# A change to a kernel

A Trainium2 kernel in raw Bass. Each change is traced through the code before it is run; then its result is given, and at the end why.

## The inputs

From the reference program:

~~~python
D_MODEL = 1024
BATCH = 1
SEQ = 256
DEPTH = 2
N_MEM = 256
POOL_WINDOWS = (2, 4, 8, 16)
N_POOL_GROUPS = 4
POOL_WIDTH = D_MODEL // 2
POOL_GROUP = POOL_WIDTH // N_POOL_GROUPS
CONV_WIDTH = D_MODEL // 2
CONV_K = 3
N_XHEADS = 4
XHEAD_DIM = D_MODEL // N_XHEADS
D_FF = 2816
N_EXPERTS = 8
TOP_K = 2
D_FF_EXPERT = 3584
EPS = 1e-6
N_DENSE = (DEPTH + 1) // 2
N_MOE = DEPTH // 2
IN_WIDTH = POOL_WIDTH + 3 * CONV_WIDTH + 2 * D_MODEL
kernel_name = "hybrid_pool_shortconv_xattn_moe"
_drawn_inputs = setup_inputs
def setup_inputs(seed: int = 0) -> dict:
    key = jax.random.key(seed)
    ks = jax.random.split(key, 32)
    f32 = jnp.float32
    def nrm(k, shape, fan_in):
        return jax.random.normal(k, shape, f32) * (fan_in ** -0.5)
    def gain(k, shape):
        return 1.0 + 0.05 * jax.random.normal(k, shape, f32)
    return {
        "x": jax.random.normal(ks[0], (BATCH, SEQ, D_MODEL), f32),
        "mem": jax.random.normal(ks[1], (BATCH, N_MEM, D_MODEL), f32),
        "g_mix": gain(ks[2], (DEPTH, D_MODEL)),
        "w_in": nrm(ks[3], (DEPTH, D_MODEL, IN_WIDTH), D_MODEL),
        "w_pool_group": nrm(ks[4], (DEPTH, N_POOL_GROUPS, POOL_GROUP, POOL_GROUP), POOL_GROUP),
        "pool_scale": gain(ks[5], (DEPTH, POOL_WIDTH)),
        "w_pool_out": nrm(ks[6], (DEPTH, POOL_WIDTH, D_MODEL), POOL_WIDTH),
        "conv_w": nrm(ks[7], (DEPTH, CONV_K, CONV_WIDTH), CONV_K),
        "w_conv_out": nrm(ks[8], (DEPTH, CONV_WIDTH, D_MODEL), CONV_WIDTH),
        "w_mix_out": nrm(ks[9], (DEPTH, D_MODEL, D_MODEL), D_MODEL),
        "g_xattn": gain(ks[10], (DEPTH, D_MODEL)),
        "g_mem": gain(ks[11], (DEPTH, D_MODEL)),
        "w_xq": nrm(ks[12], (DEPTH, D_MODEL, D_MODEL), D_MODEL),
        "w_xk": nrm(ks[13], (DEPTH, D_MODEL, D_MODEL), D_MODEL),
        "w_xv": nrm(ks[14], (DEPTH, D_MODEL, D_MODEL), D_MODEL),
        "w_xo": nrm(ks[15], (DEPTH, D_MODEL, D_MODEL), D_MODEL),
        "g_ffn": gain(ks[16], (DEPTH, D_MODEL)),
        "w_ff_gate": nrm(ks[17], (N_DENSE, D_MODEL, D_FF), D_MODEL),
        "w_ff_up": nrm(ks[18], (N_DENSE, D_MODEL, D_FF), D_MODEL),
        "w_ff_down": nrm(ks[19], (N_DENSE, D_FF, D_MODEL), D_FF),
        "w_router": nrm(ks[20], (N_MOE, D_MODEL, N_EXPERTS), D_MODEL),
        "w_e_gate": nrm(ks[21], (N_MOE, N_EXPERTS, D_MODEL, D_FF_EXPERT), D_MODEL),
        "w_e_up": nrm(ks[22], (N_MOE, N_EXPERTS, D_MODEL, D_FF_EXPERT), D_MODEL),
        "w_e_down": nrm(ks[23], (N_MOE, N_EXPERTS, D_FF_EXPERT, D_MODEL), D_FF_EXPERT),
        "g_final": gain(ks[24], (D_MODEL,)),
    }
def setup_inputs(seed=0):
    import zlib
    import numpy as np
    out = dict(_drawn_inputs(seed))
    spreads = {}
    factors = {'g_xattn': 3.273, 'g_mem': 2.887}
    for name, (base, spread) in spreads.items():
        noise = np.random.default_rng([zlib.crc32(name.encode()), seed]).standard_normal(out[name].shape)
        drawn = base * np.exp(spread * noise) if base else spread * noise
        out[name] = __import__('jax').numpy.asarray(drawn.astype(out[name].dtype))
    for name, factor in factors.items():
        out[name] = (out[name] * factor).astype(out[name].dtype)
    return out
~~~

## The kernel

This version passes the check below. Parts that the changes do not touch are left out, as marked.

~~~python
import concourse.bass as bass
from concourse import mybir
F32 = mybir.dt.float32
F32R = mybir.dt.float32r
I32 = mybir.dt.int32
ALU = mybir.AluOpType
ACT = mybir.ActivationFunctionType
AX_X = mybir.AxisListType.X
P = 128
EPS = 1e-6
UNIT = 2048
RAW = 6
SPL = 3
BIG = 3.0e38
def trunk(nc, a, out):
    SEQ, D = a["x"].shape[1:]
    DEPTH = a["w_in"].shape[0]
    NT, KD = SEQ // P, D // P
# ... lines 19 to 21 left out
    NE, DFE = a["w_e_gate"].shape[1], a["w_e_gate"].shape[3]
    NH = 4
    HD = D // NH
    C = 512
    NJ = DFE // C
    BODY = 6 * NJ
    WINDOWS = (2, 4, 8, 16)
    PAD = max(WINDOWS)
# ... lines 30 to 66 left out
    U0 = len(units)
    G_MIX, G_XATTN, G_MEM, G_FFN = (i * DEPTH * KD for i in range(4))
# ... lines 69 to 71 left out
    base = (nc.sbuf_base + 63) // 64 * 64
    at = {"top": base}
    def place(name, shape, dt, where=None):
        size = 4
        for s in shape[1:]:
            size *= s
        if where is None:
            where = at["top"]
            at["top"] += (size + 63) // 64 * 64
        return nc.alloc_sbuf_tensor_at(name, shape, dt, offset=where)
# ... lines 82 to 85 left out
    Ah = place("a_hi", [P, KD, SEQ], F32R)
    Al = place("a_lo", [P, KD, SEQ], F32R)
    Bh = place("b_hi", [P, KD, SEQ], F32R)
    Bl = place("b_lo", [P, KD, SEQ], F32R)
# ... lines 90 to 95 left out
    sc = at["top"]
    at["top"] += 32768
    ident = place("ident", [P, P], F32)
# ... lines 99 to 101 left out
    wrt = place("w_rout", [P, KD, NE], F32)
# ... lines 103 to 113 left out
    xn = place("x_norm", [P, NT, D], F32, sc)
    xm = place("mem_norm", [P, NT, D], F32, sc + 24576)
    rows = place("const_rows", [P, P], F32, sc + 8192)
    cg = place("c_gateT", [P, NG, SEQ], F32, sc)
    bg = place("b_gateT", [P, NG, SEQ], F32, sc + 4096)
    up = place("u_pool_pad", [P, NG, PAD + SEQ], F32, sc + 8192)
    s1 = place("win_sum1", [P, NG, PAD + SEQ], F32, sc + 12544)
    s2 = place("win_sum2", [P, NG, PAD + SEQ], F32, sc + 16896)
    pp = place("pooledT", [P, NG, SEQ], F32, sc + 21248)
    zc = place("conv_in_pad", [P, NG, CK - 1 + SEQ], F32, sc + 25344)
    qT = place("qT", [P, KD, SEQ], F32, sc)
    pr = place("probs", [P, NH, NT, SEQ], F32, sc + 8192)
    pT = place("probsT", [P, NH, NT, SEQ], F32, sc + 16384)
    Fh = place("ff_hi", [P, FT, SEQ], F32R, sc)
# ... lines 128 to 134 stand in the diff
        t = place(name, shape, dt, m0 + moe.off)
        n = 4
        for s in shape[1:]:
            n *= s
        moe.off += (n + 63) // 64 * 64
# ... lines 140 to 146 stand in the diff
    tri = moe("strict_upper", [P, P], F32)
    ones = moe("ones", [P, P], F32)
# ... lines 149 to 157 stand in the diff
    nvis = moe("n_visits", [P, 2], I32)
    aTh = [Mh[:, 2 * i:2 * i + 2, :].rearrange("p a b -> p (a b)").rearrange("p (f c) -> p f c", c=P) for i in range(2)]
# ... lines 160 to 167 stand in the diff
        hi_ready lo_ready unit_used sumsq_ready rstd_ready xn_ready tp_done hi_evac h_ready pads_ready u_ready b_ready
# ... lines 169 to 175 stand in the diff
    with contextlib.ExitStack() as ctx:
        ctx.enter_context(nc.sbuf_tensor("arena", [P, arena_size // 4], F32))
        ps = ctx.enter_context(nc.psum_tensor("ps", [P, 8, 512], F32))
# ... lines 179 to 181 left out
        tp_free = [ctx.enter_context(nc.semaphore(f"tp_free{i}")) for i in range(2)]
        def pair(c):
            b = 2 * (c % 3)
            return ps[:, b:b + 2, :].rearrange("p a b -> p (a b)")
        def tiles_of(c, n=4):
            return pair(c)[:, 0:n * SEQ].rearrange("p (d t) -> p d t", t=SEQ)
        def bank(b):
            return ps[:, b, :]
# ... lines 190 to 209 left out
        def u_free(c):
            return c // 3 + 1
        with nc.Block() as block:
            @block.sync
            def _(sp):
# ... lines 215 to 227 left out
                sp.dma_start(wrt[:], a["w_router"][0].rearrange("(k p) e -> p k e", p=P)).then_inc(s["wrt_loaded"], 16)
                for u in range(4, U0):
                    if u == q_start[0] + 4:
                        sp.wait_ge(s["merged_ready"], 2)
# ... lines 232 to 235 left out
                sp.wait_ge(s["merged_ready"], 2 * DEPTH)
                sp.dma_start(gbc[:], a["g_ffn"][1:2, :].broadcast_to([P, D])).then_inc(s["gbc_loaded"], 16)
                def load_expert_unit(i, e, v):
# ... lines 239 to 241 left out
                    if w == "down":
                        src = a["w_e_down"][0][bass.ds(e, 1), (j * 4 + part * 2) * P:(j * 4 + part * 2 + 2) * P, :]
                        dst = t[:, :].rearrange("p (k n) -> p k n", k=2)
                    else:
                        src = a["w_e_" + w][0][bass.ds(e, 1), part * C:(part + 1) * C, j * C:(j + 1) * C]
                        dst = t[:, :].rearrange("p (k n) -> p k n", k=4)
                    sp.wait_ge(s["lo_ready"], v * BODY + (u - RAW + 1))
                    sp.dma_start(dst, src.rearrange("e (k p) n -> p (e k) n", p=P)).then_inc(raw_loaded[u % RAW], 16)
# ... lines 250 to 252 left out
                sp.wait_ge(s["visits_ready"], 1)
                visits = sp.value_load(nvis[0:1, 0:1], min_val=NE, max_val=2 * NE)
# ... lines 255 to 261 left out
            def _(pool):
                chain = [0]
                def link(ins):
                    chain[0] += 1
                    ins.then_inc(s["pool_chain"], 1)
                    pool.wait_ge(s["pool_chain"], chain[0])
                link(pool.memset(ident[:], 0.0))
                link(pool.affine_select(out=ident[:], in_=ident[:], compare_op=ALU.not_equal, fill=1.0, base=0,
                                        pattern=[[-1, P]], channel_multiplier=1))
# ... lines 271 to 275 left out
                pool.memset(rows[ROWS // 32 * 32:, :], 0.0).then_inc(s["setup_done"], 1)
                def root(n, parts):
                    pool.wait_ge(s["sumsq_ready"], parts)
                    link(pool.tensor_tensor(sst[:, n, 0, :], ss[:, n, 0, :], ss[:, n, 1, :], ALU.add))
                    link(pool.tensor_scalar(sst[:, n, 1, :], sst[:, n, 0, :], 1.0 / D, EPS, ALU.mult, ALU.add))
                    pool.tensor_tensor(rstd[:, n, :], sst[:, n, 1, :], mhalf[:], ALU.pow).then_inc(s["rstd_ready"], 1)
                def pads(u_first):
                    pool.wait_ge(s["unit_used"], u_first + 1)
# ... lines 284 to 287 left out
                pads(z_start[0])
                for n in range(2, 6):
                    root(n, 4 * n + 4)
# ... lines 291 to 305 stand in the diff
                def copy(dst, src, scale=1.0):
                    return act.activation(dst, src, ACT.Copy, scale=scale)
                def split_to(u):
                    while p.u <= min(u, U0 - 1):
                        n = p.u
                        act.wait_ge(raw_loaded[n % RAW], 16 * (n // RAW + 1))
                        if n >= SPL:
                            act.wait_ge(s["unit_used"], n - SPL + 1)
                        size = units[n][2] * units[n][4]
                        copy(whi[n % SPL][:, 0:size], raw[n % RAW][:, 0:size]).then_inc(s["hi_ready"], 1)
                        p.u += 1
                def sumsq(src, junk, c):
                    for t in range(NT):
                        act.activation(junk[:, t, c * C:(c + 1) * C], src[:, t, c * C:(c + 1) * C], ACT.Square,
                                       accum_out=ss[:, p.n, c, t:t + 1]).then_inc(s["sumsq_ready"], 1)
                def x_sumsq():
                    for c in range(2):
                        n = p.c - 2 + c
# ... lines 324 to 339 stand in the diff
                    act.wait_ge(s["unit_used"], ue + 1)
                mem_junk = Bl[:, :, :].rearrange("p a b -> p (a b)").rearrange("p (t d) -> p t d", t=NT)
                rows_src = [("g_mix", G_MIX), ("g_xattn", G_XATTN), ("g_mem", G_MEM), ("g_ffn", G_FFN)]
                for n, r in rows_src:
                    act.dma_start(rows[r:r + DEPTH * KD, :], a[n].rearrange("l (k p) -> (l k) p", p=P)
                                  ).then_inc(s["const_loaded"], 16)
                act.wait_ge(s["setup_done"], 1)
# ... lines 347 to 360 left out
                copy(cT[:], bank(7)[:, 0:ROWS]).then_inc(s["consts_used"], 1)
# ... lines 362 to 364 left out
                for c in range(2):
                    chunk_in(ue)
                    copy(kT[:, 4 * c:4 * c + 4, :], tiles_of(p.c)).then_inc(pair_free[p.c % 3], 1)
# ... lines 368 to 371 left out
                copy(cols(vv, 0), pair(p.c).rearrange("p (t n) -> p t n", t=NT)).then_inc(pair_free[p.c % 3], 1)
                p.c += 1
                for l in range(DEPTH):
                    ue += 2
                    chunk_in(ue)
                    copy(up[:, :, PAD:], tiles_of(p.c)).then_inc(pair_free[p.c % 3], 1)
# ... lines 378 to 380 left out
                    copy(cg[:, :, :], tiles_of(p.c)).then_inc(pair_free[p.c % 3], 1)
# ... lines 382 to 384 left out
                    copy(bg[:, :, :], tiles_of(p.c)).then_inc(pair_free[p.c % 3], 1)
# ... lines 386 to 428 left out
                    for h in range(NH):
                        act.wait_ge(s["max_ready"], NH * l + h + 1)
                        src = bank(2 * ((p.c + h // 2) % 3) + h % 2).rearrange("p (t m) -> p t m", t=NT)
# ... lines 432 to 436 left out
                    def probs_t(h):
                        act.wait_ge(s["tp_done"], p.q + 1)
                        copy(pT[:, h, :, :], bank(6 + p.q % 2).rearrange("p (m t) -> p m t", m=NT)
                             ).then_inc(tp_free[p.q % 2], 1)
                        p.q += 1
                    def o_hi(h):
                        act.wait_ge(s["o_done"], NH * l + h + 1)
                        src = bank(2 * ((p.c + h // 2) % 3) + h % 2).rearrange("p (d t) -> p d t", d=2)
                        copy(Ah[:, 2 * h:2 * h + 2, :], src).then_inc(s["hi_evac"], 1)
# ... lines 446 to 463 left out
                    if l == 0:
                        for c in range(2):
                            ue += 2
                            chunk_in(ue)
                            copy(kT[:, 4 * c:4 * c + 4, :], tiles_of(p.c)).then_inc(pair_free[p.c % 3], 1)
                            p.c += 1
                        evac_norm(Ah, G_FFN)
                        for f in range(2):
                            for i, (c0, n) in enumerate(FCH):
# ... lines 473 to 480 left out
                                act.wait_ge(pair_free[(p.c - 1) % 3], u_free(p.c - 1))
                                copy(Fh[:, 4 * i:4 * i + nf, :], st2[i % 2][:, 0:nf, :]).then_inc(s["hi_evac"], 1)
# ... lines 483 to 487 left out
                        ue += 2
                        chunk_in(ue)
                        copy(cols(vv, 0), pair(p.c).rearrange("p (t n) -> p t n", t=NT)).then_inc(pair_free[p.c % 3], 1)
# ... lines 491 to 502 stand in the diff
                    act.wait_ge(s["unit_used"], v * BODY + (u - SPL + 1))
                    copy(whi[u % SPL][:], raw[u % RAW][:]).then_inc(s["hi_ready"], 1)
                def gathered_hi(n):
                    act.wait_ge(s["g_done"], n)
                    copy(heh, ps[:, 2:4, :].rearrange("p a (k c) -> p (a k) c", c=P)).then_inc(s["hehi_ready"], 1)
# ... lines 508 to 523 stand in the diff
                                if j:
                                    act.wait_ge(s["act_ready"], v * NJ + j)
                                act.activation(silu_t[:], bank(2 * (j % 2)), ACT.Silu).then_inc(s["silu_ready"], 1)
# ... lines 527 to 533 stand in the diff
                chain = [0]
                def link(ins):
                    chain[0] += 1
                    ins.then_inc(s["dve_chain"], 1)
                    dve.wait_ge(s["dve_chain"], chain[0])
                def split_to(u):
                    while p.u <= min(u, U0 - 1):
# ... lines 541 to 543 left out
                        dve.tensor_tensor(wlo[n % SPL][:, 0:size], raw[n % RAW][:, 0:size],
                                          whi[n % SPL][:, 0:size].bitcast(F32), ALU.subtract).then_inc(s["lo_ready"], 1)
                        p.u += 1
                def minus(dst, src, hi):
                    return dve.tensor_tensor(dst, src, hi.bitcast(F32), ALU.subtract)
                def hi_wait():
                    p.h += 1
                    dve.wait_ge(s["hi_evac"], p.h)
                def normalize(src, dst):
                    dve.wait_ge(s["rstd_ready"], p.n + 1)
                    for t in range(NT):
                        dve.tensor_scalar(dst[:, t, :], src[:, t, :], rstd[:, p.n, t:t + 1], None, ALU.mult
                                          ).then_inc(s["xn_ready"], 1)
                    p.n += 1
                def evac_norm(dst, hi, row):
                    for kk in range(KD // 2):
                        hi_wait()
                        src = bank(6 + p.q % 2).rearrange("p (k t) -> p k t", k=2)
                        for k in range(2):
                            n = 2 * kk + k
                            ins = dve.scalar_tensor_tensor(out=dst[:, n, :], in0=src[:, k, :],
                                                           scalar=cT[:, row + n:row + n + 1],
                                                           in1=hi[:, n, :].bitcast(F32), op0=ALU.mult, op1=ALU.subtract)
                        ins.then_inc(tp_free[p.q % 2], 1)
                        p.q += 1
                def x_add(ue):
                    split_to(ue + 2)
                    dve.wait_ge(s["unit_used"], ue + 1)
# ... lines 572 to 577 left out
                def free(c):
                    return pair_free[c % 3]
                dve.wait_ge(s["setup_done"], 1)
# ... lines 581 to 593 left out
                for l in range(DEPTH):
# ... lines 595 to 605 left out
                    for g, w in enumerate(WINDOWS):
                        src = (s1, s2)[g % 2]
                        last = dve.scalar_tensor_tensor(out=pp[:, g, :], in0=src[:, g, PAD:], scalar=1.0 / w,
# ... lines 609 to 612 left out
                    for g in range(NG):
                        src = (s1, s2)[g % 2]
                        last = dve.tensor_tensor(pp[:, g, 0:PAD], src[:, g, PAD:2 * PAD], inv[:, g, :], ALU.mult)
# ... lines 616 to 628 left out
                    for j in range(CK):
                        for g in range(NG):
                            r = R_CONV + (l * CK + j) * NG + g
                            w = cT[:, r:r + 1]
                            if j == 0:
                                last = dve.tensor_scalar(cg[:, g, :], zc[:, g, 0:SEQ], w, None, ALU.mult)
                            else:
                                last = dve.scalar_tensor_tensor(out=cg[:, g, :], in0=zc[:, g, j:j + SEQ], scalar=w,
# ... lines 637 to 683 left out
                    for h in range(NH):
                        dve.wait_ge(s["scores_done"], NH * l + h + 1)
                        src = bank(2 * ((p.c + h // 2) % 3) + h % 2).rearrange("p (t m) -> p t m", t=NT)
# ... lines 687 to 699 left out
                    for h in range(NH):
                        hi_wait()
                        src = bank(2 * ((p.c + h // 2) % 3) + h % 2).rearrange("p (d t) -> p d t", d=2)
# ... lines 703 to 717 left out
                    if l == 0:
# ... lines 719 to 723 left out
                        for f in range(2):
                            for i, (c0, n) in enumerate(FCH):
# ... lines 726 to 730 left out
                                dve.wait_ge(free(p.c), u_free(p.c))
                                p.c += 1
                                dve.wait_ge(s["unit_used"], ue + 1)
                                t_ = st2[i % 2][:, 0:nf, :]
                                ins = dve.tensor_tensor(t_, t_, tiles_of(p.c, nf), ALU.mult)
                                ins.then_inc(free(p.c), 1)
                                hi_wait()
                                minus(Fl[:, 4 * i:4 * i + nf, :], t_, Fh[:, 4 * i:4 * i + nf, :]).then_inc(s["ff_ready"], 1)
# ... lines 739 to 741 left out
                                x_add(ue)
                        normalize(x, xn)
                        ue += 2
# ... lines 745 to 762 stand in the diff
                    link(last)
                    link(dve.tensor_reduce(r[:], tmp[:], AX_X, ALU.max))
                    for t in range(NT):
# ... lines 766 to 798 stand in the diff
                    ins.then_inc(s["s_ready"], 1)
                def gathered_lo(n):
                    dve.wait_ge(s["hehi_ready"], n)
                    minus(hel, ps[:, 2:4, :].rearrange("p a (k c) -> p (a k) c", c=P), heh).then_inc(s["he_ready"], 1)
                def expert_lo(i, v):
                    u = U0 + i
                    dve.wait_ge(s["hi_ready"], v * BODY + (u + 1))
                    minus(wlo[u % SPL][:], raw[u % RAW][:], whi[u % SPL][:]).then_inc(s["lo_ready"], 1)
                def act_lo(j, v):
                    dve.wait_ge(s["acthi_ready"], v * NJ + (j + 1))
                    minus(aTl[j % 2], bank(6).rearrange("p (f c) -> p f c", c=P), aTh[j % 2]).then_inc(s["actT_ready"], 1)
                def add_piece(n, v):
                    dve.wait_ge(s["sc_done"], v * 4 + (n + 1))
# ... lines 812 to 828 stand in the diff
                            if i == gu_start(j) + 5:
                                dve.wait_ge(s["unit_used"], v * BODY + (U0 + gu_start(j) + 4))
                                dve.wait_ge(s["silu_ready"], v * NJ + (j + 1))
                                dve.tensor_tensor(act_t[:], silu_t[:], bank(2 * (j % 2) + 1), ALU.mult
# ... lines 833 to 840 left out
                        if i == gu_start(3) + 5:
                            dve.wait_ge(s["ts_done"], v + 1)
                            dve.tensor_copy(ST[:], bank(7)[:, 0:SEQ])
# ... lines 844 to 850 stand in the diff
                PASSES = ((0, 0), (0, 1), (1, 0))
                def take_pair():
                    if p.c >= 3:
# ... lines 854 to 856 left out
                def chunk_t(n_units, xs, ready):
                    take_pair()
                    o = tiles_of(p.c)
                    for j in range(n_units):
# ... lines 861 to 863 left out
                        for k in range(nk):
                            ready(k0 + k)
                            for d in range(nn // P):
                                for n, (wi, xi) in enumerate(PASSES):
                                    first = j == 0 and k == 0 and n == 0
                                    last = j == n_units - 1 and k == nk - 1 and n == 2
                                    ins = pe.matmul(o[:, d, :], w[wi][:, k, d * P:(d + 1) * P], xs[xi][:, k0 + k, :],
                                                    start=first and d % 2 == 0, stop=last, skip_group_check=True)
                        ins.then_inc(s["unit_used"], 1)
                        p.u += 1
                    p.c += 1
                def chunk_n(n_units, xs, ready):
                    take_pair()
                    o = pair(p.c).rearrange("p (t n) -> p t n", t=NT)
                    for j in range(n_units):
# ... lines 879 to 888 left out
                        ins.then_inc(s["unit_used"], 1)
                        p.u += 1
                    p.c += 1
                def once(sem, value_of):
                    seen = [0]
                    def ready(k):
                        v = value_of(k)
                        if v > seen[0]:
                            pe.wait_ge(sem, v)
                            seen[0] = v
# ... lines 899 to 901 left out
                def take_bank():
                    if tpn[p.q % 2]:
                        pe.wait_ge(tp_free[p.q % 2], tpn[p.q % 2])
# ... lines 905 to 919 left out
                def normed(q0):
                    seen = set()
                    def ready(k):
                        q = q0 + k // 2
                        if q not in seen:
                            seen.add(q)
                            pe.wait_ge(tp_free[q % 2], q // 2 + 1)
# ... lines 927 to 934 left out
                ready = normed(q_mem)
# ... lines 936 to 940 left out
                for l in range(DEPTH):
                    ready = normed(q_h)
# ... lines 943 to 960 left out
                    ready = once(s["merged_ready"], lambda k: 2 * l + k // 4 + 1)
# ... lines 962 to 966 left out
                    ready = normed(q_h)
# ... lines 968 to 991 left out
                    def head_out(h):
# ... lines 993 to 995 left out
                        pe.wait_ge(tp_free[q % 2], q // 2 + 1)
# ... lines 997 to 1012 left out
                    def ready(k):
                        h = k // 2
                        if h not in seen:
                            seen.add(h)
                            c = c_o + h // 2
                            if h % 2:
                                pe.wait_ge(pair_free[c % 3], u_free(c))
                            else:
                                pe.wait_ge(s["o_ready"], NH // 2 * l + h // 2 + 1)
# ... lines 1022 to 1026 left out
                    if l == 0:
                        transposes(xm, 2, 4)
                        ready = normed(q_mem)
# ... lines 1030 to 1033 left out
                        ready = normed(q_h)
                        for f in range(2):
                            for i in range(len(FCH)):
                                chunk_t(2, XA, ready)
                                chunk_t(2, XA, already)
                            ready = already
# ... lines 1040 to 1043 left out
                        q_h = p.q
                        transposes(xn, 0, KD // 2)
                    else:
                        ready = normed(p.q)
# ... lines 1048 to 1082 stand in the diff
                        u = U0 + gu_start(j) + first + part
                        pe.wait_ge(s["lo_ready"], v * BODY + (u + 1))
                        w = [t[u % SPL][:, :].rearrange("p (k n) -> p k n", k=4) for t in (whi, wlo)]
                        for k in range(4):
                            for n, (wi, xi) in enumerate(PASSES):
                                ins = pe.matmul(o, (heh, hel)[xi][:, 4 * part + k, :], w[wi][:, k, :],
                                                start=part == 0 and k == 0 and n == 0,
                                                stop=part == 1 and k == 3 and n == 2)
                        ins.then_inc(s["unit_used"], 1)
# ... lines 1092 to 1098 left out
                def down(j, i0, v):
                    pe.wait_ge(s["actT_ready"], v * NJ + (j + 1))
                    for part in range(2):
                        u = U0 + i0 + part
                        pe.wait_ge(s["lo_ready"], v * BODY + (u + 1))
                        w = [t[u % SPL][:, :].rearrange("p (k n) -> p k n", k=2) for t in (whi, wlo)]
                        for k in range(2):
                            f = 2 * part + k
                            for c in range(2):
                                for n, (wi, xi) in enumerate(PASSES):
                                    ins = pe.matmul(bank(4 + c), (aTh, aTl)[xi][j % 2][:, f, :],
                                                    w[wi][:, k, c * C:(c + 1) * C],
                                                    start=j == 0 and f == 0 and n == 0,
                                                    stop=j == NJ - 1 and f == 3 and n == 2)
                        ins.then_inc(s["unit_used"], 1)
                def scatter(n, v):
                    t, c = n // 2, n % 2
                    for m, y in enumerate((yh, yl)):
# ... lines 1117 to 1125 stand in the diff
                        if j == 0:
                            pe.wait_ge(s["he_ready"], v + 1)
                        gate_up(j, 0, bank(2 * (j % 2)), v)
                        if j:
                            act_t_(j - 1, v)
                        gate_up(j, 2, bank(2 * (j % 2) + 1), v)
                        if j == 0:
                            pe.wait_ge(s["y_ready"], v + 1)
                            scatter(0, v)
                            scatter(1, v)
                        elif j < 3:
                            pe.wait_ge(s["xadd_done"], v * 4 + (j + 1))
                            scatter(j + 1, v)
# ... lines 1139 to 1147 stand in the diff
                            down(j - 1, gu_start(j) + 4, v)
                    act_t_(NJ - 1, v)
                    gather(v + 2)
                    down(NJ - 1, BODY - 2, v)
        with nc.Block() as block:
            @block.scalar
            def _(act):
                act.activation(yh, ps[:, 4:6, :].rearrange("p a b -> p (a b)"), ACT.Copy, scale=gc[:, 0:1]
# ... lines 1156 to 1161 left out
            def _(dve):
                dve.wait_ge(s["tail_y"], 1)
                dve.scalar_tensor_tensor(out=yl, in0=ps[:, 4:6, :].rearrange("p a b -> p (a b)"), scalar=gc[:, 0:1],
                                         in1=yh.bitcast(F32), op0=ALU.mult, op1=ALU.subtract).then_inc(s["tail_yl"], 1)
                for n in range(4):
                    dve.wait_ge(s["tail_sc"], n + 1)
                    xs = x[:, n // 2, n % 2 * C:(n % 2 + 1) * C]
                    dve.tensor_tensor(xs, xs, bank(n), ALU.add).then_inc(s["tail_x"], 1)
                dve.wait_ge(s["tail_r"], 2)
                dve.wait_ge(s["gfin_loaded"], 16)
                for t in range(NT):
                    dve.scalar_tensor_tensor(out=hg[:, t, :], in0=x[:, t, :], scalar=rstd[:, 8, t:t + 1], in1=gbc[:],
                                             op0=ALU.mult, op1=ALU.mult).then_inc(s["tail_o"], 1)
# ... lines 1175 to 1191 left out
            def _(sp):
                for t in range(NT):
                    sp.wait_ge(s["tail_o"], t + 1)
                    sp.dma_start(out[0, t * P:(t + 1) * P, :], hg[:, t, :]).then_inc(s["stored"], 16)
# ... lines 1196 to 1211 left out
~~~

## The check

Each version is built for the chip and then run in the instruction-level simulator with its race detector on. The run must end, and the outputs must be finite and agree with the reference within bounds. A version can fail by a data race, a semaphore race, a deadlock, NaN or inf, wrong values, a read of memory that it has not written, or a refusal by the build. The simulator fills memory that was never written with NaN and refuses most reads of bytes that still belong to an earlier tile.

## Change 1, to the kernel above

~~~diff
--- before.py
+++ after.py
@@ -128,7 +128,6 @@
     Fl = place("ff_lo", [P, FT, SEQ], F32R, sc + FT * SEQ * 4)
     st2 = [place(f"ff_tmp{i}", [P, 4, SEQ], F32, sc + 22528 + 4096 * i) for i in range(2)]
     hg = place("h_tok", [P, NT, D], F32, sc + 8192)
-    hTf = place("hT_full", [P, KD, SEQ], F32, sc + 16384)
     gbc = place("g_rows", [P, D], F32, sc + 24576)
     m0 = moe_top
     def moe(name, shape, dt):
@@ -140,7 +139,7 @@
         assert moe.off <= 16384
         return t
     moe.off = 0
-    S = moe("sel_tok", [P, NT, P], F32R)
+    S = moe("sel_tok", [P, NT, P], F32)
     ST = moe("sel_slot", [P, SEQ], F32R)
     gc = moe("gate_slot", [P, 1], F32)
     iota = moe("iota_slots", [P, P], F32)
@@ -149,9 +148,10 @@
     silu_t = moe("silu_tmp", [P, C], F32)
     act_t = moe("act_tok", [P, C], F32)
     rev = moe("rev_index", [P, NT, NE], F32)
-    lg = moe("logits", [P, NT, NE], F32)
     rt = [moe(f"route{i}", [P, NT, NE], F32) for i in range(6)]
     rc = [moe(f"route_c{i}", [P, NT], F32) for i in range(8)]
+    wrh = moe("w_rout_hi", [P, KD, NE], F32R)
+    wrl = moe("w_rout_lo", [P, KD, NE], F32R)
     posm = moe("rank", [P, NT, 2 * NE + 1], F32)
     gate2 = moe("gate", [P, NT, 2 * NE], F32)
     cnt = moe("count", [P, 2], F32)
@@ -160,8 +160,6 @@
     aTl = [Ml[:, 2 * i:2 * i + 2, :].rearrange("p a b -> p (a b)").rearrange("p (f c) -> p f c", c=P) for i in range(2)]
     yh = Mh[:, 4:8, :].rearrange("p a b -> p (a b)")
     yl = Ml[:, 4:8, :].rearrange("p a b -> p (a b)")
-    hth = Bh[:, :, :].rearrange("p a b -> p (a b)").rearrange("p (t d) -> p t d", t=NT)
-    htl = Bl[:, :, :].rearrange("p a b -> p (a b)").rearrange("p (t d) -> p t d", t=NT)
     heh = Ah[:, 0:4, :].rearrange("p a b -> p (a b)").rearrange("p (k c) -> p k c", c=P)
     hel = Al[:, 0:4, :].rearrange("p a b -> p (a b)").rearrange("p (k c) -> p k c", c=P)
     names = """const_loaded mem_loaded x_loaded wpg_loaded wrt_loaded gbc_loaded setup_done consts_done consts_used
@@ -169,7 +167,7 @@
         pooled_ready group_done yp_ready conv_ready yc_ready gate_ready merged_f merged_ready x_ready kv_ready q_ready
         scores_done max_ready exp_done probs_ready pT_ready o_done o_ready silu_done ff_act ff_ready mixer_read
         attn_done act_chain dve_chain pool_chain
-        hT_ready hg_ready hgh_ready htok_ready logits_done sel_ready rank_done exp2_done visits_ready zero_done
+        wrh_ready wrl_ready hg_ready logits_done hot_ready gate2_ready sel_ready rank_done exp2_done visits_ready zero_done
         t_done g_done sc_done ts_done silu_ready acthi_ready hehi_ready yhi_ready act_ready actT_ready he_ready y_ready
         xadd_done st_ready s_ready tail_y tail_yl tail_sc tail_x tail_ss tail_r tail_o gfin_loaded stored""".split()
     import contextlib
@@ -291,15 +289,21 @@
                 pads(z_start[1])
                 root(6, 28)
                 pool.wait_ge(s["merged_ready"], 2 * DEPTH)
-                link(pool.iota(iota[:, :], pattern=[[1, P]], base=0, channel_multiplier=0,
+                link(pool.iota(iota[:, :], pattern=[[1, P]], base=1, channel_multiplier=0,
                                allow_small_or_imprecise_dtypes=True))
                 link(pool.iota(rev[:, :, :], pattern=[[0, NT], [-1, NE]], base=NE, channel_multiplier=0,
                                allow_small_or_imprecise_dtypes=True))
                 link(pool.memset(ones[:], 1.0))
                 link(pool.affine_select(out=tri[:], in_=ones[:], compare_op=ALU.is_gt, fill=0.0, base=0,
                                         pattern=[[1, P]], channel_multiplier=-1))
-                pool.memset(posm[:, :, 2 * NE:2 * NE + 1], -1000.0).then_inc(s["setup_done"], 1)
+                pool.memset(ST[:].bitcast(F32), 0.0)
+                pool.memset(gc[:], 0.0)
+                pool.memset(posm[:, :, 2 * NE:2 * NE + 1], -1.0).then_inc(s["setup_done"], 1)
                 root(7, 32)
+                pool.wait_ge(s["gbc_loaded"], 16)
+                for t in range(NT):
+                    pool.wait_ge(s["xn_ready"], 2 * 7 + t + 1)
+                    pool.tensor_tensor(hg[:, t, :], xn[:, t, :], gbc[:, :], ALU.mult).then_inc(s["hg_ready"], 1)
             @block.scalar
             def _(act):
                 p = At()
@@ -324,16 +328,13 @@
                         act.wait_ge(pair_free[n % 3], u_free(n))
                         sumsq(x, xn, c)
                     p.n += 1
-                def evac_norm(dst, row, full=False):
+                def evac_norm(dst, row):
                     for kk in range(KD // 2):
                         act.wait_ge(s["tp_done"], p.q + 1)
                         src = bank(6 + p.q % 2).rearrange("p (k t) -> p k t", k=2)
                         for k in range(2):
                             ins = copy(dst[:, 2 * kk + k, :], src[:, k, :], cT[:, row + 2 * kk + k:row + 2 * kk + k + 1])
-                        if full:
-                            ins.then_inc(tp_free[p.q % 2], 1)
-                        else:
-                            ins.then_inc(s["hi_evac"], 1)
+                        ins.then_inc(s["hi_evac"], 1)
                         p.q += 1
                 def chunk_in(ue):
                     split_to(ue + 2)
@@ -491,12 +492,10 @@
                         p.c += 1
                         evac_norm(Ah, G_MIX + KD)
                     else:
-                        evac_norm(hTf, G_FFN + KD, full=True)
-                for t in range(NT):
-                    act.wait_ge(s["hg_ready"], t + 1)
-                    copy(hth[:, t, :], hg[:, t, :]).then_inc(s["hgh_ready"], 1)
-                act.wait_ge(s["sel_ready"], 1)
-                act.activation(rc[3][:], rc[2][:], ACT.Exp).then_inc(s["exp2_done"], 1)
+                        act.wait_ge(s["wrt_loaded"], 16)
+                        act.wait_ge(s["merged_ready"], 2 * DEPTH)
+                        copy(wrh[:], wrt[:]).then_inc(s["wrh_ready"], 1)
+                        evac_norm(Ah, G_FFN + KD)
                 def expert_hi(i, v):
                     u = U0 + i
                     act.wait_ge(raw_loaded[u % RAW], v * (16 * BODY // RAW) + 16 * (u // RAW + 1))
@@ -508,16 +507,11 @@
                 def act_hi(j, v):
                     act.wait_ge(s["t_done"], v * NJ + (j + 1))
                     copy(aTh[j % 2], bank(6).rearrange("p (f c) -> p f c", c=P)).then_inc(s["acthi_ready"], 1)
-                gathered_hi(1)
-                act.wait_ge(s["visits_ready"], 1)
-                visits = act.value_load(nvis[0:1, 0:1], min_val=NE, max_val=2 * NE)
-                act.wait_ge(s["zero_done"], 1)
-                with act.Fori(0, visits) as v:
-                    for i in range(BODY):
+                def visit(v, more):
+                    act.wait_ge(s["unit_used"], v * BODY + U0)
+                    copy(yh, ps[:, 4:6, :].rearrange("p a b -> p (a b)"), gc[:, 0:1]).then_inc(s["yhi_ready"], 1)
+                    for i in range(2, BODY):
                         expert_hi(i, v)
-                        if i == 1:
-                            act.wait_ge(s["unit_used"], v * BODY + U0)
-                            copy(yh, ps[:, 4:6, :].rearrange("p a b -> p (a b)"), gc[:, 0:1]).then_inc(s["yhi_ready"], 1)
                         for j in range(NJ):
                             if i == gu_start(j) + 3:
                                 act.wait_ge(s["unit_used"], v * BODY + (U0 + gu_start(j) + 2))
@@ -527,7 +521,21 @@
                                 if j:
                                     act_hi(j - 1, v)
                     act_hi(NJ - 1, v)
-                    gathered_hi(v + 2)
+                    if more:
+                        expert_hi(BODY, v)
+                        gathered_hi(v + 2)
+                        expert_hi(BODY + 1, v)
+                expert_hi(0, 0)
+                act.wait_ge(s["sel_ready"], 1)
+                act.activation(rc[3][:], rc[2][:], ACT.Exp).then_inc(s["exp2_done"], 1)
+                expert_hi(1, 0)
+                gathered_hi(1)
+                act.wait_ge(s["zero_done"], 1)
+                act.wait_ge(s["visits_ready"], 1)
+                last_visit = act.value_load(nvis[0:1, 1:2], min_val=NE - 1, max_val=2 * NE - 1)
+                with act.Fori(0, last_visit) as v:
+                    visit(v, True)
+                visit(last_visit, False)
             @block.vector
             def _(dve):
                 p = At()
@@ -745,18 +753,17 @@
                         split_to(ue + 2)
                         p.c += 1
                         evac_norm(Al, Ah, G_MIX + KD)
-                dve.wait_ge(s["gbc_loaded"], 16)
-                dve.wait_ge(s["xn_ready"], 2 * p.n)
-                for t in range(NT):
-                    dve.tensor_tensor(hg[:, t, :], xn[:, t, :], gbc[:, :], ALU.mult).then_inc(s["hg_ready"], 1)
-                for t in range(NT):
-                    dve.wait_ge(s["hgh_ready"], t + 1)
-                    minus(htl[:, t, :], hg[:, t, :], hth[:, t, :]).then_inc(s["htok_ready"], 1)
                 dve.wait_ge(s["setup_done"], 2)
+                dve.wait_ge(s["wrh_ready"], 1)
+                minus(wrl[:], wrt[:], wrh[:]).then_inc(s["wrl_ready"], 1)
+                for c in range(p.c - 3, p.c):
+                    dve.wait_ge(free(c), u_free(c))
+                dve.memset(ps[:, 4:6, :], 0.0).then_inc(s["zero_done"], 1)
+                evac_norm(Al, Ah, G_FFN + KD)
                 dve.wait_ge(s["logits_done"], 1)
-                link(dve.tensor_copy(lg[:], bank(0)[:, 0:NT * NE].rearrange("p (t e) -> p t e", t=NT)))
+                lg = ps[:, 0:2, 0:NE]
                 def first_max(src, top, hot, tmp, r):
-                    link(dve.tensor_reduce(top[:], src[:], AX_X, ALU.max))
+                    link(dve.tensor_reduce(top[:], src, AX_X, ALU.max))
                     for t in range(NT):
                         last = dve.scalar_tensor_tensor(out=tmp[:, t, :], in0=src[:, t, :], scalar=top[:, t:t + 1],
                                                         in1=rev[:, t, :], op0=ALU.is_equal, op1=ALU.mult)
@@ -766,33 +773,10 @@
                         last = dve.tensor_scalar(hot[:, t, :], rev[:, t, :], r[:, t:t + 1], None, ALU.is_equal)
                     link(last)
                 first_max(lg, rc[0], rt[0], rt[1], rc[4])
-                link(dve.scalar_tensor_tensor(out=rt[2][:], in0=rt[0][:], scalar=-BIG, in1=lg[:], op0=ALU.mult, op1=ALU.add))
-                first_max(rt[2], rc[1], rt[3], rt[1], rc[5])
-                link(dve.tensor_tensor(rt[4][:], rt[0][:], rt[3][:], ALU.add))
+                link(dve.scalar_tensor_tensor(out=rt[2][:], in0=rt[0][:], scalar=-BIG, in1=lg, op0=ALU.mult, op1=ALU.add))
+                first_max(rt[2][:], rc[1], rt[3], rt[1], rc[5])
+                dve.tensor_tensor(rt[4][:], rt[0][:], rt[3][:], ALU.add).then_inc(s["hot_ready"], 1)
                 dve.tensor_tensor(rc[2][:], rc[1][:], rc[0][:], ALU.subtract).then_inc(s["sel_ready"], 1)
-                dve.wait_ge(s["exp2_done"], 1)
-                link(dve.tensor_scalar(rc[4][:], rc[3][:], 1.0, None, ALU.add))
-                link(dve.reciprocal(rc[5][:], rc[4][:]))
-                link(dve.tensor_tensor(rc[6][:], rc[3][:], rc[5][:], ALU.mult))
-                for t in range(NT):
-                    last = dve.tensor_scalar(rt[5][:, t, :], rt[3][:, t, :], rc[6][:, t:t + 1], None, ALU.mult)
-                link(last)
-                for t in range(NT):
-                    last = dve.scalar_tensor_tensor(out=gate2[:, t, 0:NE], in0=rt[0][:, t, :], scalar=rc[5][:, t:t + 1],
-                                                    in1=rt[5][:, t, :], op0=ALU.mult, op1=ALU.add)
-                link(last)
-                link(dve.tensor_copy(gate2[:, :, NE:2 * NE], gate2[:, :, 0:NE]))
-                dve.wait_ge(s["rank_done"], 1)
-                rk = bank(1)[:, 0:NT * NE].rearrange("p (t e) -> p t e", t=NT)
-                link(dve.scalar_tensor_tensor(out=rt[1][:], in0=rk, scalar=1.0, in1=rt[4][:], op0=ALU.add, op1=ALU.mult))
-                link(dve.tensor_scalar(posm[:, :, 0:NE], rt[1][:], -1.0, None, ALU.add))
-                link(dve.tensor_scalar(posm[:, :, NE:2 * NE], rt[1][:], -1.0 - P, None, ALU.add))
-                link(dve.tensor_reduce(cnt[:, 0:1], bank(1)[:, NT * NE:(NT + 1) * NE], AX_X, ALU.max))
-                link(dve.tensor_scalar(cnt[:, 1:2], cnt[:, 0:1], float(P), float(NE), ALU.is_gt, ALU.mult))
-                link(dve.tensor_scalar(nvis[:, 0:1], cnt[:, 1:2], float(NE), None, ALU.add))
-                link(dve.tensor_scalar(nvis[:, 1:2], cnt[:, 0:1], float(P), 1.0, ALU.is_gt, ALU.add))
-                dve.memset(ST[:].bitcast(F32), 0.0)
-                dve.memset(gc[:], 0.0).then_inc(s["visits_ready"], 1)
                 def select(col):
                     for t in range(NT):
                         ins = dve.tensor_scalar(S[:, t, :], iota[:], posm[:, t, col], None, ALU.is_equal)
@@ -812,17 +796,13 @@
                     t, c = n // 2, n % 2
                     xs = x[:, t, c * C:(c + 1) * C]
                     dve.tensor_tensor(xs, xs, bank(6 if n == 0 else 7), ALU.add).then_inc(s["xadd_done"], 1)
-                select(slice(0, 1))
-                gathered_lo(1)
-                visits = dve.value_load(nvis[0:1, 0:1], min_val=NE, max_val=2 * NE)
-                with dve.Fori(0, visits) as v:
-                    for i in range(BODY):
+                def visit(v, more):
+                    dve.wait_ge(s["yhi_ready"], v + 1)
+                    dve.scalar_tensor_tensor(out=yl, in0=ps[:, 4:6, :].rearrange("p a b -> p (a b)"),
+                                             scalar=gc[:, 0:1], in1=yh.bitcast(F32), op0=ALU.mult,
+                                             op1=ALU.subtract).then_inc(s["y_ready"], 1)
+                    for i in range(2, BODY):
                         expert_lo(i, v)
-                        if i == 1:
-                            dve.wait_ge(s["yhi_ready"], v + 1)
-                            dve.scalar_tensor_tensor(out=yl, in0=ps[:, 4:6, :].rearrange("p a b -> p (a b)"),
-                                                     scalar=gc[:, 0:1], in1=yh.bitcast(F32), op0=ALU.mult,
-                                                     op1=ALU.subtract).then_inc(s["y_ready"], 1)
                         for j in range(NJ):
                             if j and i == gu_start(j) + 3:
                                 act_lo(j - 1, v)
@@ -844,7 +824,40 @@
                             dve.tensor_copy(gc[:], bank(7)[:, SEQ:SEQ + 1]).then_inc(s["st_ready"], 1)
                             select(bass.ds(v + 1, 1))
                     act_lo(NJ - 1, v)
-                    gathered_lo(v + 2)
+                    if more:
+                        expert_lo(BODY, v)
+                        gathered_lo(v + 2)
+                        expert_lo(BODY + 1, v)
+                expert_lo(0, 0)
+                dve.wait_ge(s["rank_done"], 1)
+                rk = bank(2)[:, 0:NT * NE].rearrange("p (t e) -> p t e", t=NT)
+                link(dve.scalar_tensor_tensor(out=posm[:, :, 0:NE], in0=rk, scalar=1.0, in1=rt[4][:], op0=ALU.add,
+                                              op1=ALU.mult))
+                select(slice(0, 1))
+                dve.tensor_scalar(posm[:, :, NE:2 * NE], posm[:, :, 0:NE], -float(P), None, ALU.add)
+                link(dve.tensor_reduce(cnt[:, 0:1], bank(2)[:, NT * NE:(NT + 1) * NE], AX_X, ALU.max))
+                link(dve.tensor_scalar(cnt[:, 1:2], cnt[:, 0:1], float(P), float(NE), ALU.is_gt, ALU.mult))
+                dve.tensor_scalar(nvis[:, 0:1], cnt[:, 1:2], float(NE), None, ALU.add)
+                dve.tensor_scalar(nvis[:, 1:2], cnt[:, 1:2], float(NE - 1), None, ALU.add).then_inc(s["visits_ready"], 1)
+                dve.wait_ge(s["exp2_done"], 1)
+                link(dve.tensor_scalar(rc[4][:], rc[3][:], 1.0, None, ALU.add))
+                link(dve.reciprocal(rc[5][:], rc[4][:]))
+                link(dve.tensor_tensor(rc[6][:], rc[3][:], rc[5][:], ALU.mult))
+                for t in range(NT):
+                    last = dve.tensor_scalar(rt[5][:, t, :], rt[3][:, t, :], rc[6][:, t:t + 1], None, ALU.mult)
+                link(last)
+                for t in range(NT):
+                    last = dve.scalar_tensor_tensor(out=gate2[:, t, 0:NE], in0=rt[0][:, t, :], scalar=rc[5][:, t:t + 1],
+                                                    in1=rt[5][:, t, :], op0=ALU.mult, op1=ALU.add)
+                link(last)
+                dve.tensor_copy(gate2[:, :, NE:2 * NE], gate2[:, :, 0:NE]).then_inc(s["gate2_ready"], 1)
+                expert_lo(1, 0)
+                gathered_lo(1)
+                dve.wait_ge(s["visits_ready"], 1)
+                last_visit = dve.value_load(nvis[0:1, 1:2], min_val=NE - 1, max_val=2 * NE - 1)
+                with dve.Fori(0, last_visit) as v:
+                    visit(v, True)
+                visit(last_visit, False)
             @block.tensor
             def _(pe):
                 p = At()
@@ -1048,35 +1061,29 @@
                         transposes(xn, 0, KD // 2)
                 for c in range(p.c - 3, p.c):
                     pe.wait_ge(pair_free[c % 3], c // 3 + 1)
-                pe.wait_ge(s["wrt_loaded"], 16)
-                for t in range(NT):
-                    for k in range(KD):
-                        if t == 0:
-                            ready(k)
-                        ins = pe.matmul(bank(0)[:, t * NE:(t + 1) * NE], hTf[:, k, t * P:(t + 1) * P], wrt[:, k, :],
-                                        start=k == 0, stop=k == KD - 1)
+                pe.wait_ge(s["wrl_ready"], 1)
+                for k in range(KD):
+                    ready(k)
+                    for t in range(NT):
+                        for n, (wi, xi) in enumerate(PASSES):
+                            ins = pe.matmul(bank(t)[:, 0:NE], (Ah, Al)[xi][:, k, t * P:(t + 1) * P],
+                                            (wrh, wrl)[wi][:, k, :], start=k == 0 and n == 0,
+                                            stop=k == KD - 1 and n == 2)
                 ins.then_inc(s["logits_done"], 1)
-                pe.wait_ge(s["sel_ready"], 1)
+                pe.wait_ge(s["hot_ready"], 1)
                 sel = rt[4]
-                pe.matmul(bank(1)[:, 0:NE], tri[:], sel[:, 0, :], start=True, stop=True)
-                pe.matmul(bank(1)[:, NE:2 * NE], ones[:], sel[:, 0, :], start=True, stop=False)
-                pe.matmul(bank(1)[:, NE:2 * NE], tri[:], sel[:, 1, :], start=False, stop=True)
-                pe.matmul(bank(1)[:, 2 * NE:3 * NE], ones[:], sel[:, 0, :], start=True, stop=False)
-                pe.matmul(bank(1)[:, 2 * NE:3 * NE], ones[:], sel[:, 1, :], start=False, stop=True
+                pe.matmul(bank(2)[:, 0:NE], tri[:], sel[:, 0, :], start=True, stop=True)
+                pe.matmul(bank(2)[:, NE:2 * NE], ones[:], sel[:, 0, :], start=True, stop=False)
+                pe.matmul(bank(2)[:, NE:2 * NE], tri[:], sel[:, 1, :], start=False, stop=True)
+                pe.matmul(bank(2)[:, 2 * NE:3 * NE], ones[:], sel[:, 0, :], start=True, stop=False)
+                pe.matmul(bank(2)[:, 2 * NE:3 * NE], ones[:], sel[:, 1, :], start=False, stop=True
                           ).then_inc(s["rank_done"], 1)
-                pe.wait_ge(s["visits_ready"], 1)
-                for b in (4, 5):
-                    for n in range(2):
-                        ins = pe.matmul(bank(b)[:, n * SEQ:(n + 1) * SEQ], ST[:, 0:P], ST[:, :], start=True, stop=True)
-                ins.then_inc(s["zero_done"], 1)
                 def gather(n):
                     pe.wait_ge(s["s_ready"], n)
                     for k in range(KD):
                         o = bank(2 + k // 4)[:, (k % 4) * P:(k % 4 + 1) * P]
                         for t in range(NT):
-                            for m, h in enumerate((hth, htl)):
-                                ins = pe.matmul(o, h[:, t, k * P:(k + 1) * P], S[:, t, :], start=t == 0 and m == 0,
-                                                stop=t == NT - 1 and m == 1)
+                            ins = pe.matmul(o, hg[:, t, k * P:(k + 1) * P], S[:, t, :], start=t == 0, stop=t == NT - 1)
                     ins.then_inc(s["g_done"], 1)
                 def gate_up(j, first, o, v):
                     for part in range(2):
@@ -1117,9 +1124,11 @@
                         ins = pe.matmul(bank(6 if n == 0 else 7), ST[:, t * P:(t + 1) * P], y[:, c * C:(c + 1) * C],
                                         start=m == 0, stop=m == 1)
                     ins.then_inc(s["sc_done"], 1)
-                for t in range(NT):
-                    pe.wait_ge(s["htok_ready"], t + 1)
+                pe.wait_ge(s["hg_ready"], NT)
                 gather(1)
+                pe.wait_ge(s["zero_done"], 1)
+                pe.wait_ge(s["gate2_ready"], 1)
+                pe.wait_ge(s["visits_ready"], 1)
                 visits = pe.value_load(nvis[0:1, 0:1], min_val=NE, max_val=2 * NE)
                 with pe.Fori(0, visits) as v:
                     for j in range(NJ):
@@ -1139,9 +1148,9 @@
                         elif j == 3:
                             pe.wait_ge(s["xadd_done"], v * 4 + 4)
                             for t in range(NT):
-                                pe.transpose(bank(7)[:, t * P:(t + 1) * P], S[:, t, :].bitcast(F32), ident[:])
+                                pe.transpose(bank(7)[:, t * P:(t + 1) * P], S[:, t, :], ident[:])
                             for t in range(NT):
-                                ins = pe.matmul(bank(7)[:, SEQ:SEQ + 1], S[:, t, :].bitcast(F32),
+                                ins = pe.matmul(bank(7)[:, SEQ:SEQ + 1], S[:, t, :],
                                                 gate2[:, t, bass.ds(v, 1)], start=t == 0, stop=t == NT - 1)
                             ins.then_inc(s["ts_done"], 1)
                         if j:
~~~

### Trace

1. Hunks in order.
- `hTf` is removed. `S` becomes F32. `lg` leaves SBUF, and `wrh`, `wrl` [P,8,8] F32R enter the moe area.
- The `hth`/`htl` aliases of Bh/Bl go. Semaphores `hT/hgh/htok_ready` go, and `wrh/wrl/hot/gate2_ready` come.
- Pool: iota base 1, memsets of ST and gc, posm column 16 set to -1, and hg computed on Pool.
- Act: `evac_norm` loses `full`; wrh is copied and Ah evacuated; the loop becomes `visit`, with units 0 and 1 of the next visit moved ahead and the last visit peeled.
- DVE: wrl, a memset of banks 4-5, Al evacuation, and lg read from banks 0-1. The rank comes from bank 2, select is moved ahead of the counts, and the gates move after them.
- PE: split logits in banks 0 and 1, rank in bank 2, no zero matmuls, and an F32 gather into banks 2-3.

2. Does the moe area fit 16384? Sizes: S 1024, ST 1024, gc 64, iota, tri and ones 1536, silu and act 4096, rev 64, rt 384, rc 512, wrh and wrl 512, posm 192, gate2 128, cnt 64, nvis 64. That is 9664 bytes, so the assert holds. The start `moe_top` is not printed. Every early writer there (Pool, Act) waits `merged_ready` 2*DEPTH first, as Pool did before.

3. Do the new index values agree? posm[0:8] = (rank+1)*sel: 1..256 for selected tokens, 0 otherwise. iota runs 1..128, so 0 matches nothing. Columns 8..15 subtract 128, giving 1..128 for the second slot and otherwise at most 0. Column 16 is -1. The last select uses column v+1, at most 16, inside 17 columns. The values are right.

4. Pool hg: gbc_loaded 16, then xn_ready 15 and 16. DVE's old wait was 2*p.n = 16 with p.n = 8, so norm 7 produces 15 and 16. hg occupies sc+8192..16384, xn sc..8192, gbc sc+24576, all disjoint. The old use of the hg bytes, `pr`, ended in PE transposes before the x that this norm reads. PE waits `hg_ready` NT = 2. Ordered.

5. Ah and Al: Act writes Ah after `tp_done` and increments `hi_evac`. DVE waits `hi_wait()`, writes Al and increments tp_free. PE's `normed` waits tp_free, which covers both. Ah's earlier readers on PE are matmuls issued before the transposes. Later `heh` overwrites Ah after g_done 1, which follows the logits on PE. wrl waits wrh_ready, and PE waits wrl_ready. Act's wait on wrt_loaded replaces PE's. Closed.

6. Zero of banks 4-5: DVE waits the last three `free(c)` at u_free(c), so PE chunks there are evacuated. PE's next write to banks 4-5 is `down`, after zero_done. Act's yh copy follows zero_done, and gc was memset by Pool before setup_done 2, for which DVE waited before zero_done. The first `down` matmul has start=True, so stale written-bits do not matter there. Closed.

7. lg = `ps[:, 0:2, 0:NE]`, read by tensor_reduce and scalar_tensor_tensor, with the other tensor (`rev` or `rt[0]`) in SBUF. The Trainium skill's PSUM page allows VectorE one PSUM tensor input, and each of these has one. The logits use a separate bank per t, so interleaving t within k with start at k==0, n==0 does not clear the other group. PE writes next to bank 2, and only after hot_ready, which follows the last linked read of lg. Clean.

8. Next, the prefetch across visits. Act, unit BODY = 42: waits unit_used v*42+U0+40, meaning units 0..39 of the visit are used. PE reaches that before its last `down`. Unit 43 waits U0+41, satisfied by the first half of `down(NJ-1, BODY-2)`, which needs actT_ready 7, given earlier by act_lo(6). gather(v+2) precedes that down, and its s_ready comes from the select in gu_start(3)+5. No cycle. 42 is divisible by 3 and 6, so slots repeat. For v=0, units 0 and 1 precede the loop; the peeled visit with v=last has more=False. Counts agree: hi_ready and lo_ready per visit are 42. SP still loads by the nvis[0,0] count, guarded by lo_ready. nvis[0,1] is 7 or 15, inside its bounds.

9. Rank and first gather share bank 2; who orders them? PE writes the rank in bank(2) columns 0..23 and increments rank_done. DVE then runs:
 - `posm[:, :, 0:NE]` from rk (columns 0..15), linked;
 - `select(slice(0, 1))`, whose last instruction does `ins.then_inc(s["s_ready"], 1)`, so s_ready = 1;
 - `dve.tensor_scalar(posm[:, :, NE:2 * NE], ...)`;
 - `link(dve.tensor_reduce(cnt[:, 0:1], bank(2)[:, NT * NE:(NT + 1) * NE], AX_X, ALU.max))`, reading bank 2, columns 16..23.

 PE after rank: `pe.wait_ge(s["hg_ready"], NT)`, then `gather(1)`, which waits `s_ready` 1 and nothing else. For k = 0, `o = bank(2 + 0)[:, 0:P]`, columns 0..127 of bank 2, start=True. Its write covers columns 16..23.

10. Does another wait stand between? PE's waits on zero_done, gate2_ready and visits_ready all come after `gather(1)`. hg_ready comes from Pool, which waits only for gbc and xn_ready, both ahead of the routing. s_ready is raised two DVE instructions before the reduce. Nothing orders the reduce before the gather. In the old code the whole of routing, the cnt reduce included, preceded select, and the rank sat in bank 1, which gather does not write. The new order exposes it: the same bytes, and the same bank and quadrants. The PSUM page also makes a TensorE write with a VectorE read of one bank and quadrant a collision error. If the gather wins, cnt holds activations instead of the token count, and nvis may be wrong as well.

11. Remaining places. The S transposes and the gc matmul are now F32 against F32 `ident` and gate2, legal pairs; gate2 is covered by gate2_ready. The first gather is F32 by F32, with each column group run start to stop before the next. rt[4] is read by DVE after rank_done, which follows hot_ready. For nvis, every printed value_load waits visits_ready, attached to the later of the two writes. The exp needs sel_ready, then raises exp2_done; Act's expert_hi(0,0) ahead of it waits only on raw and unit_used. No hang found.

12. Weighing: one fault, present on every schedule as an unordered pair: the DVE tensor_reduce of bank 2 against the PE gather(1) write of bank 2. The detector should meet it before any output is compared. Wrong counts would be a later consequence. The forecast is a data race.

Verdict before the run: it fails with a data race (chance of passing: 6 in 100).

### Result

The version failed with a data race.

~~~text
PsumBankConflict: PSUM bank conflict (core 0): PE WRITE(ps) and the earlier DVE READ(ps) both use PSUM bank 2, partitions 0-31, and nothing orders them: the earlier instruction is DVE instruction #372 and engine PE is only synchronized with DVE instructions through #370.
Prior Instruction I-2955 : DVE TensorReduce out=[dt.float32@count_130_set:[[2, 128], [1, 1]]] in=[dt.float32@ps_set+1040:[[4096, 128], [1, 8]]] op=AluOpType.max axis=AxisListType.X  update:S[dve_chain]++1
Current Instruction I-8698 :  PE Matmult wait:S[s_ready]>=1 out=[dt.float32@ps_set+1024:[[4096, 128], [1, 128]]] in=[dt.float32@sel_tok_103_set:[[256, 128], [1, 128]], dt.float32@h_tok_101_set:[[2048, 128], [1, 128]]] start_tensor_calc=True stop_tensor_calc=False tile_size=(128, 128) tile_position=(0, 0) 
  Fi
~~~

## Trying a fix

Steps 9 and 10 of the trace already found this fault: the prior instruction, DVE #372, is the `count` reduce at `ps_set+1040`, column 16 of bank 2. The current one is the first matmul of `gather(1)` at `ps_set+1024`, whose `s_ready` wait reaches DVE only through #370.

~~~diff
--- before.py
+++ after.py
@@ -834,7 +834,7 @@
                 link(dve.scalar_tensor_tensor(out=posm[:, :, 0:NE], in0=rk, scalar=1.0, in1=rt[4][:], op0=ALU.add,
                                               op1=ALU.mult))
+                link(dve.tensor_reduce(cnt[:, 0:1], bank(2)[:, NT * NE:(NT + 1) * NE], AX_X, ALU.max))
                 select(slice(0, 1))
                 dve.tensor_scalar(posm[:, :, NE:2 * NE], posm[:, :, 0:NE], -float(P), None, ALU.add)
-                link(dve.tensor_reduce(cnt[:, 0:1], bank(2)[:, NT * NE:(NT + 1) * NE], AX_X, ALU.max))
                 link(dve.tensor_scalar(cnt[:, 1:2], cnt[:, 0:1], float(P), float(NE), ALU.is_gt, ALU.mult))
                 dve.tensor_scalar(nvis[:, 0:1], cnt[:, 1:2], float(NE), None, ALU.add)
~~~

The reduce becomes a linked instruction ahead of `select`, so `s_ready` 1 now follows both DVE reads of bank 2, and `gather(1)` cannot overlap them. Every semaphore keeps its count, no space is added, and the reduce needs only `rank_done`, so no wait cycle appears. The remaining risk is a second fault in the visit loop or the peeled visit, which the first run never reached; their printed counts agree, so a pass is likely. Chance of passing: 86 in 100.

The patched version passed the check.

The pass confirms that linking the reduce ahead of `select` orders both rank reads before `gather(1)`; it does not show how either order behaves on a chip, where the patched version was not run. The patch cures the fault. It gives up only the start of the first selection and gather ahead of the reduce; a `visits_ready` wait ahead of `gather(1)` would also order them, but it would hold the gather until the visit counts are written. The visit loop and the peeled visit passed too.

## Why change 1 failed

The rule is the Trainium skill's PSUM page: two engines on one bank and quadrant need an order; and a semaphore does not cover what its engine does after raising it. Before the change, the rank sat in bank 1, and `select` followed both reads.

On a chip an overlap raises a collision error, and a gather that wins replaces the counts, so the visit count may be wrong (not run).

The trace in hindsight. The forecast of a data race was right, and steps 9 and 10 decided it. Recounted and holding: 9664 bytes in the moe area, `xn_ready` 15 and 16, 42 units per visit, `unit_used` U0+40 and U0+41. Step 2 left `moe_top` open, and step 4's account of `pr` and step 6's of the last chunks rest partly on lines left out. The patched version keeps the gates after the first selection, the prefetch across visits, the Pool product, the memset and the F32 selection, so the check found no fault in them. Step 12 named one fault, and the patched run showed no second.

To carry over. When a semaphore-raising instruction is moved ahead of other instructions on its engine, list the reads and writes that now come after it, and check each against what the released engine does next: by bytes in SBUF, by bank and quadrant in PSUM. Each conflicting pair needs another order. Here one of the two reads of the rank bank stayed behind the signal while the result had moved into the gather's bank.
